# A change to a kernel

A Trainium2 kernel in raw Bass. Each change is traced through the code before it is run; then its result is given, and at the end why.

## The inputs

From the reference program:

~~~python
D_MODEL = 1024
BATCH = 1
SEQ = 1024
DEPTH = 2
GRID_W = 64
CTX_LEN = 256
CHUNK = 64
LN_EPS = 1e-5
GLA_WIDTH = D_MODEL // 2
GLA_HEADS = 4
GLA_DV = GLA_WIDTH // GLA_HEADS
GLA_DK = GLA_DV // 2
GLA_GATE_RANK = 16
GLA_GATE_NORM = 16.0
GLA_SIZES = (GLA_HEADS * GLA_DK, GLA_HEADS * GLA_DK, GLA_WIDTH, GLA_WIDTH, GLA_GATE_RANK, GLA_GATE_RANK)
GLA_COLS = sum(GLA_SIZES)
RWKV_WIDTH = D_MODEL // 2
RWKV_HEAD_DIM = 64
RWKV_HEADS = RWKV_WIDTH // RWKV_HEAD_DIM
RWKV_DECAY_RANK = 64
RWKV_ICLR_RANK = 64
RWKV_DECAY_SCALE = 0.6065306597
RWKV_GN_EPS = 64e-5
RWKV_SIZES = (RWKV_WIDTH, RWKV_WIDTH, RWKV_WIDTH, RWKV_WIDTH, RWKV_DECAY_RANK, RWKV_DECAY_RANK, RWKV_ICLR_RANK, RWKV_ICLR_RANK)
RWKV_COLS = sum(RWKV_SIZES)
EVEN_IN = GLA_COLS + RWKV_COLS
EVEN_OUT = GLA_WIDTH + RWKV_WIDTH
MLSTM_INNER = 2 * D_MODEL
MLSTM_HEADS = 4
MLSTM_DH = MLSTM_INNER // MLSTM_HEADS
QKV_BLOCK = 4
CONV_K = 3
kernel_name = 'hybrid_gla_rwkv7_mlstm_prefix_flow_block'
~~~

The reference program's inputs, by name, type and shape:

~~~text
x: float32 [1, 1024, 1024]
c: float32 [1, 1024]
ctx: float32 [1, 256, 1024]
c_ctx: float32 [1024]
mod_w: float32 [2, 1024, 3072]
mod_b: float32 [2, 3072]
ln_g: float32 [2, 1024]
ln_b: float32 [2, 1024]
e_w_in: float32 [1, 1024, 3872]
e_w_out: float32 [1, 1024, 1024]
gla_wa2_f: float32 [1, 16, 256]
gla_ba_f: float32 [1, 256]
gla_wa2_b: float32 [1, 16, 256]
gla_ba_b: float32 [1, 256]
gla_norm_g: float32 [1, 128]
rwkv_mu: float32 [1, 2304]
rwkv_w0_f: float32 [1, 512]
rwkv_ww2_f: float32 [1, 64, 512]
rwkv_w0_b: float32 [1, 512]
rwkv_ww2_b: float32 [1, 64, 512]
rwkv_a0_f: float32 [1, 512]
rwkv_wa2_f: float32 [1, 64, 512]
rwkv_a0_b: float32 [1, 512]
rwkv_wa2_b: float32 [1, 64, 512]
rwkv_k_k: float32 [1, 512]
rwkv_k_a: float32 [1, 512]
rwkv_r_k: float32 [1, 512]
rwkv_gn_g: float32 [1, 512]
rwkv_gn_b: float32 [1, 512]
o_w_in: float32 [1, 1024, 4096]
o_w_out: float32 [1, 2048, 1024]
ml_conv_w: float32 [1, 3, 3, 1, 2048]
ml_conv_b: float32 [1, 2048]
ml_wq: float32 [1, 512, 4, 4]
ml_wk: float32 [1, 512, 4, 4]
ml_wv: float32 [1, 512, 4, 4]
ml_wi_f: float32 [1, 6144, 4]
ml_bi_f: float32 [1, 4]
ml_wf_f: float32 [1, 6144, 4]
ml_bf_f: float32 [1, 4]
ml_wi_b: float32 [1, 6144, 4]
ml_bi_b: float32 [1, 4]
ml_wf_b: float32 [1, 6144, 4]
ml_bf_b: float32 [1, 4]
ml_norm_g: float32 [1, 2048]
ml_skip: float32 [1, 2048]
~~~

## The kernel

This version passes the check below. Parts that the changes do not touch are left out, as marked.

~~~python
from itertools import count as count_from
from contextlib import ExitStack, contextmanager
import numpy as np
import concourse.bass as bass
from concourse import mybir
F32 = mybir.dt.float32
F32R = mybir.dt.float32r
I32 = mybir.dt.int32
ALU = mybir.AluOpType
ACT = mybir.ActivationFunctionType
P = 128
D = 1024
CTX = 256
SEQ = 1024
T = CTX + SEQ
# ... lines 16 to 18 left out
CH = 128
NCH = T // CH
CTXCH = CTX // CH
# ... lines 22 to 33 left out
HEADS1 = 4
DH = 512
# ... lines 36 to 42 left out
    one = np.float32
# ... lines 44 to 60 left out
    at, n = {}, 0
    for k, v in constants().items():
        at[k] = (n, n + v.shape[1])
# ... lines 64 to 111 left out
GCOLS = 3 * D // GROUPS4
# ... lines 113 to 123 left out
        last = pe.transpose(G.PS[:, bank + i // 4, (i % 4) * P:(i % 4 + 1) * P], modrow[:, i * P:(i + 1) * P], G.c("ident"))
    return last
def mod_columns(dve, G, bank, layer):
    src = G.PS[:, bank:bank + 2, :].rearrange("p a b -> p (a b)")[:, 0:GCOLS].rearrange("p (i g r) -> p g i r", g=GROUPS4, r=32)
# ... lines 128 to 130 left out
    g, at, n, _ = GATE_PIECES[piece]
# ... lines 132 to 145 left out
def front_program(nc, A, G, xnat, hi, lo, w, wlr, win, modw, modb, modrow, gates_sb, full, rows, c_rows, cols1):
    PS = G.PS
# ... lines 148 to 153 left out
    sems = ("consts x_in c_in c_ps rows_in zeroed modb_in w0 w1 w2 w3 mod_k cols cols_sb cond_sb mod_ps mod_row vec_ps vec_sb gates_ps gate_row "
            "gate_ps gate_sb stored w_in small_in turned taken hi_ok lo_dve lo_pool")
    with phase(nc, sems) as (block, s):
# ... lines 157 to 195 left out
        def _(pe):
# ... lines 197 to 224 left out
            for n, (k, at, m) in enumerate(jobs):
# ... lines 226 to 230 left out
                if n == COLS_AT:
# ... lines 232 to 234 left out
                    for h in range(2):
                        turned = pe.transpose(PS[:, 0, P * (h + 1):P * (h + 1) + q], rows[0:q, 1 + h, :], G.c("ident")[0:q, 0:q])
# ... lines 237 to 320 left out
    PS = G.PS
# ... lines 322 to 365 left out
def project_split(pe, PS, bank, wh, wl, hh, hl, pieces, at=0):
# ... lines 367 to 373 left out
def flat(PS, bank, rows=P, n=T):
    return PS[0:rows, bank:bank + 3, :].rearrange("p a b -> p (a b)")[:, 0:n]
# ... lines 376 to 418 left out
def values_phase(nc, A, G, hi, lo, free, win, w, wh, wl, wvh, wvl, wlr):
# ... lines 420 to 423 left out
    PS = G.PS
    sems = ("w_in0 w_in1 first_hi first_lo hi_ok lo_pool lr_ps lg_ok m_in0 m_in1 mod_k zeroed modb_in mod_row vec_ps vec_sb gate_ps gate_sb "
            "v_ps v_sb v_out0 v_out1 small step")
    with phase(nc, sems) as (block, s):
        w_in, m_in, v_out = [s["w_in0"], s["w_in1"]], [s["m_in0"], s["m_in1"]], [s["v_out0"], s["v_out1"]]
        def part(q):
# ... lines 430 to 544 left out
def project_phase(nc, A, G, xnat, hi, lo, LW, LA):
    win = A.p["e_w_in"][0].rearrange("(k p) n -> p k n", p=P)
    with ExitStack() as ctx:
# ... lines 548 to 559 left out
        more = sb("pair_bufs", [P, 6, T])
        bufs = [free[:, (2 + i) * T:(3 + i) * T] for i in range(6)] + [more[:, i] for i in range(6)]
        sg, aa, rt, kt, (K, R, kk, khs) = bufs[0:2], bufs[2:4], bufs[4:6], bufs[6:8], bufs[8:12]
        wab = sb("w_pair_lr", [P, 2, P])
        PL = sb("PL", [P, 2, NCH])
        half, ka1 = sb("half", [P, 2]), sb("ka1", [P, 4])
        mus, keep = sb("mix_mus", [P, 18, 4]), sb("mix_keep", [P, 18])
        blk = sb("blocks_out", [P, NCH, 2, 32])
        PS = G.PS
# ... lines 569 to 585 left out
        last = len(TILES0) - 1
        sems = ("w_in0 w_in1 hi_ok lo_ok prod evicted mixed posted stored0 stored1 step consts lr_in k_in r_in v_in "
                "pp_ps by_act by_dve sq_ok c_ok ln_ok root e_ok pl_ok ready0 ready1 rk_ok kh_ok st0 st1 st_pl st_bonus pstep half_ok blk_st")
        with phase(nc, sems) as (block, s):
# ... lines 590 to 743 left out
            def _(act):
# ... lines 745 to 787 left out
                for n in range(last + 1):
# ... lines 789 to 793 left out
                    src = flat(PS, 3 * (n % 2))
# ... lines 795 to 836 left out
                        prep_step.add(dve.tensor_tensor_scan(o, G.c("ones"), x, 0.0, ALU.mult, ALU.add))
# ... lines 838 to 928 left out
def rwkv_units(nc, A, G):
    with ExitStack() as ctx:
# ... lines 931 to 936 left out
        G.cst_rwkv = sb("cst_rwkv", [P, G.ends[4] - G.ends[3]])
        U, Ut, tmp = sb("blocks", [P, 32, 32]), sb("blocks_t", [P, 32, 32]), sb("block_tmp", [P, 256])
        XQ, XE = sb("inv_first", [P, NCH, 64]), sb("inv_other", [P, NCH, 32])
# ... lines 940 to 947 left out
        PS = G.PS
        loads = " ".join(f"ld{c}" for c in range(NCH))
        sems = (loads + " consts once zero bx_ps bx_sb kx_ps kx_sb rk_sb nat_ps nat_sb z_ps z_sb rel_in inv_ok zt_ok zu_st zt_st x_in y32_ps y32_sb "
# ... lines 951 to 958 left out
        def part(c, at, d=0, n=P):
# ... lines 960 to 976 left out
        with phase(nc, sems) as (block, s):
# ... lines 978 to 1065 left out
            def _(pe):
# ... lines 1067 to 1111 left out
                def y32(n):
# ... lines 1113 to 1119 left out
                    for j in range(HC):
                        for h in range(2):
                            i = 2 * j + h
                            c = slots(n).start + j
                            for b in range(2):
                                for d in range(2):
                                    k1, k2 = PAIRED[d][b]
                                    first = XQ[block32(k1), i, 32 * (k1 % 2):32 * (k1 % 2) + 32] if b == d else XE[block32(k1), i]
                                    last = pe.matmul(PS[block32(k2), 0, 32 * i:32 * i + 32], N[block32(k1), 0, d, c, h, block32(k2)],
                                                     first, start=True, stop=True)
# ... lines 1130 to 1368 left out
                def root(p, i):
                    t, w = pieces(piece(p, i))
                    act.wait_ge(s["vr_ps"], 3 * p + i + 1)
                    act.activation(sq[:, t], PS[:, stat_bank(p, piece(p, i)), 0:w], ACT.Ln, scale=1.0 / 64, bias=eps[:]).then_inc(s["vr_sb"], 1)
                    if i == 2:
                        act.wait_ge(s["vr_sb"], 3 * (p + 1))
                        act.activation(sq[:], sq[:], ACT.Exp, scale=-0.5).then_inc(s["rt_ok"], 1)
# ... lines 1376 to 1577 left out
def gla_units(nc, A, G):
    with ExitStack() as ctx:
# ... lines 1580 to 1592 left out
        PS = G.PS
        TURNED = [(0, CTX), (CTX, T)]
        sems = ("zero bl_zero next_in third_bank s_zero eps_ok lgr_ok st_in0 st_in1 nat_in0 nat_in1 v_in0 v_in1 sg_in0 sg_in1 x_ps x_sb log_ok sum_ok a_ok turned begun ready scored merged "
# ... lines 1596 to 1617 left out
        SPANS = [(0, 8), (8, NCH)]
        SCORE_ORDER = [[8, 9, 0, 1, 2, 3, 4, 5, 6, 7], list(range(NCH))]
        def half(u):
# ... lines 1621 to 1625 left out
        def rows(d):
# ... lines 1627 to 1632 left out
        with phase(nc, sems) as (block, s):
# ... lines 1634 to 1686 left out
            def _(pe):
# ... lines 1688 to 1744 left out
                def turn(h):
                    pe.wait_ge(s["ready"], level_ready(h, NLEV))
                    pe.wait_ge(s["vr_sb"], 3 * (h + 1))
                    if h + 1 < GLA_HEADS:
                        pe.wait_ge(s["base_sb"], h + 2)
                    for j in range(3):
                        if j == 2:
                            pe.wait_ge(s["kn_sb"], 3 * h + 1)
                        for i, c in enumerate(chunks(j)):
                            last = pe.transpose(PS[:, prep_bank(j), i * P:(i + 1) * P], k[:, h % 2, c * CH:(c + 1) * CH], G.c("ident"))
                        last.then_inc(s["kn_ps"], 1)
# ... lines 1756 to 1797 left out
                def variance(h):
                    if h == GLA_HEADS - 1:
                        pe.wait_ge(s["ln_ok"], h)
                    for i in range(3):
                        t, m = piece(i)
                        pe.wait_ge(s["squared"], 3 * h + i + 1)
                        pe.matmul(PS[:, 3 + i, 0:m], G.c("ones"), sq[:, h % 2, t], start=True, stop=True).then_inc(s["var_ps"], 1)
# ... lines 1805 to 1837 left out
            def _(act):
                step = Steps(act, s["act_step"])
                def backward(h):
# ... lines 1841 to 1844 left out
                    for j, dst in enumerate((q, k)):
                        for lo, hi in TURNED:
                            act.activation(dst[rows(1), h % 2, lo:hi], nat[rows(1), h % 2, j, lo:hi][:, ::-1], ACT.Copy).then_inc(s["turned"], 1)
                def gate_in(h):
                    if h:
                        act.wait_ge(s["a_ok"], h)
# ... lines 1851 to 1857 left out
                def log_in(h):
                    act.activation(l[:], l[:], ACT.Ln, bias=G.c("ones")[:, 0:1]).then_inc(s["log_ok"], 1)
                def decays(h):
# ... lines 1861 to 1863 left out
                    act.activation(total(0), x[:], ACT.Exp, scale=1.0 / 16).then_inc(s["a_ok"], 1)
                def queries(h):
                    act.wait_ge(s["ready"], level_ready(h, NLEV))
                    if h == 0:
                        act.wait_ge(s["zero"], 4)
                    else:
                        act.wait_ge(s["o_ps"], 3 * h)
                    act.activation(qd[rows(0), 0], q[rows(0), h % 2], ACT.Copy).then_inc(s["qd_ok"], 1)
                    for lo, hi in TURNED:
                        act.activation(qd[rows(1), 1, lo:hi], q[rows(1), h % 2, lo:hi][:, ::-1], ACT.Copy).then_inc(s["qd_ok"], 1)
# ... lines 1874 to 1887 left out
                def blocks(h):
                    act.wait_ge(s["merged"], NF * (h + 1))
                    if h == 0:
                        act.wait_ge(s["zero"], 2)
# ... lines 1892 to 1899 left out
                def far(h):
                    act.wait_ge(s["scored"], level_scored(h, NF))
                    if h == 0:
                        act.wait_ge(s["zero"], 2)
# ... lines 1904 to 1921 left out
                def log_var(h):
                    act.wait_ge(s["var_ps"], 3 * h + 3)
                    act.activation(sq[:, h % 2], flat(PS, 3), ACT.Ln, scale=1.0 / P, bias=eps[:]).then_inc(s["ln_ok"], 1)
                def root(h):
                    act.wait_ge(s["ln_ok"], h + 1)
                    if h < GLA_HEADS - 1:
                        act.activation(sq[:, h % 2], sq[:, h % 2], ACT.Exp, scale=-0.5).then_inc(s["root"], 1)
                    else:
                        for i in range(3):
                            t, m = piece(i)
                            act.activation(sq[:, h % 2, t], sq[:, h % 2, t], ACT.Exp, scale=-0.5).then_inc(s["root"], 1)
# ... lines 1933 to 1974 left out
            def _(pool):
                pool.memset(AT[:, 0].rearrange("p d c t -> p (d c t)"), 0.0).then_inc(s["zero"], 1)
                pool.wait_ge(s["zero"], 1)
                pool.memset(AT[:, 1].rearrange("p d c t -> p (d c t)"), 0.0).then_inc(s["zero"], 1)
                pool.wait_ge(s["zero"], 2)
                pool.memset(qd[rows(1), 0], 0.0).then_inc(s["zero"], 1)
                pool.wait_ge(s["zero"], 3)
                pool.memset(qd[rows(0), 1], 0.0).then_inc(s["zero"], 1)
            @block.vector
            def _(dve):
# ... lines 1985 to 1989 left out
                def first(h):
                    dve.wait_ge(s["a_ok"], h + 1)
                    dve.wait_ge(s["turned"], 4 * (h + 1))
# ... lines 1993 to 2007 left out
                def merge(h, lv):
# ... lines 2009 to 2014 left out
                    dve.copy_predicated(BL[:, h % 2],
                                        G.c(f"parted{LEVELS[lv]}").bitcast(I32)[:, None, :].broadcast_to([P, 2 * NCH, BLK]),
                                        flat(PS, 0).rearrange("p (c t) -> p c t", t=BLK)).then_inc(s["merged"], 1)
# ... lines 2018 to 2074 left out
def out0_phase(nc, A, G, w_out, x_of, xnew, extra):
    with ExitStack() as ctx:
# ... lines 2077 to 2087 left out
        PS = G.PS
        def whole(buf, u):
            return buf[:, 2 * (u % 2):2 * (u % 2) + 2, :].rearrange("p a (k t) -> p (a k) t", t=P)
        sems = ("y_in0 y_in1 y_in2 y_in3 t_in0 t_in1 w_in0 w_in1 wh_ok wl_ok yh_ok yl_ok th_ok tl_ok row_in x_in0 x_in1 x_in2 used tile_used "
                "taken summed mean_ok root added stored step eps_ok extra_in")
        FIRST = 4
        with phase(nc, sems) as (block, s):
# ... lines 2095 to 2102 left out
            def _(sp):
# ... lines 2104 to 2122 left out
                for j in range(2, KT):
# ... lines 2124 to 2129 left out
                    if j == 3:
                        sp.dma_start(gate[:], A.gates_d[0:2].rearrange("g p n -> p g n")).then_inc(s["row_in"], 16)
                        for i, v in enumerate(("ln_g", "ln_b")):
                            sp.dma_start(ln[:, i], A.p[v][0:1, :].broadcast_to([P, D])).then_inc(s["row_in"], 16)
# ... lines 2134 to 2175 left out
            def _(dve):
                step = Steps(dve, s["step"])
                def take(n):
                    if n >= FIRST:
                        dve.wait_ge(s["tile_used"], n - FIRST + 1)
                        dve.wait_ge(s["added"], n - 3)
                    gt = gate[:, 1 if n < CTXCH else 0]
                    dve.tensor_tensor(r[:, n % 4], PS[:, 2 * (n % 4):2 * (n % 4) + 2, :].rearrange("p a b -> p (a b)"), gt,
                                      ALU.mult).then_inc(s["taken"], 1)
# ... lines 2185 to 2206 left out
                dve.wait_ge(s["row_in"], 48)
# ... lines 2208 to 2220 left out
                def root(n):
                    act.wait_ge(s["mean_ok"], n + 1)
                    if n >= 2:
                        act.wait_ge(s["added"], n - 1)
                    act.activation(rstd[:, n % 2, 0:1], mv[:, n % 2, 1:2], ACT.Sqrt, bias=eps[:]).then_inc(s["root"], 1)
# ... lines 2226 to 2253 left out
def out1_phase(nc, A, G, B, w_out, x_of, store):
    with ExitStack() as ctx:
# ... lines 2256 to 2269 left out
        PS = G.PS
# ... lines 2271 to 2275 left out
        def half(buf, u):
            a = 2 * ((u + 2) % 3)
            return buf[:, a:a + 2, :].rearrange("p a (k t) -> p (a k) t", t=P)
        sems = ("y_in0 y_in1 y_in2 y_in3 t_in0 t_in1 w_in0 w_in1 wh_ok wl_ok yh_ok yl_ok th_ok tl_ok row_in x_in0 x_in1 used half_used "
                "taken summed mean_ok root added stored0 stored1 stored2 step eps_ok")
        with phase(nc, sems) as (block, s):
# ... lines 2282 to 2290 left out
            def _(sp):
# ... lines 2292 to 2306 left out
                for k in range(2, NT1):
# ... lines 2308 to 2314 left out
                    if k == 6:
                        sp.dma_start(gate, A.gates_d[2]).then_inc(s["row_in"], 16)
                        for i, v in enumerate(("ln_g", "ln_b")):
                            sp.dma_start(ln[:, i], A.p[v][1:2, :].broadcast_to([P, D])).then_inc(s["row_in"], 16)
# ... lines 2319 to 2363 left out
            def _(dve):
                step = Steps(dve, s["step"])
                def take(n):
                    if n >= FIRST:
                        dve.wait_ge(s["half_used"], 2 * (n - FIRST + 1))
                    if n >= 3:
                        dve.wait_ge(stored[n % 3], 16 * (n // 3))
                    dve.tensor_tensor(r[:, n % 3], PS[:, 2 * (n % 4):2 * (n % 4) + 2, :].rearrange("p a b -> p (a b)"), gate,
                                      ALU.mult).then_inc(s["taken"], 1)
# ... lines 2373 to 2394 left out
                dve.wait_ge(s["row_in"], 48)
# ... lines 2396 to 2399 left out
            def _(act):
                def high(u):
                    act.wait_ge(t_in[u % 2], 16 * (u // 2 + 1))
                    slot_used(act, u)
                    act.activation(half(yh, u), raw_half(u), ACT.Copy).then_inc(s["th_ok"], 1)
                def root(n):
                    act.wait_ge(s["mean_ok"], n + 1)
                    if n >= 2:
                        act.wait_ge(s["added"], n - 1)
                    act.activation(rstd[:, n % 2, 0:1], mv[:, n % 2, 1:2], ACT.Sqrt, bias=eps[:]).then_inc(s["root"], 1)
# ... lines 2410 to 2435 left out
            def _(pool):
                for u in range(UNITS):
                    pool.wait_ge(s["th_ok"], u + 1)
                    slot_used(pool, u)
                    pool.tensor_tensor(half(yl, u), raw_half(u), half(yh, u).bitcast(F32), ALU.subtract).then_inc(s["tl_ok"], 1)
PADW = GRID_W + 2
QSCALE = float(DH) ** -0.5
def mlstm_inputs(nc, A, G, B):
    TILES = NT1
    with ExitStack() as ctx:
# ... lines 2446 to 2462 left out
        PS = G.PS
# ... lines 2464 to 2467 left out
        def high_part(eng, i, src=None):
            return eng.activation(wh[i][:], w[:, i] if src is None else src, ACT.Copy)
        def low_part(eng, i, src=None):
# ... lines 2471 to 2479 left out
        sems = ("zero w_in0 w_in1 hi_ok lo_ok bd_ok bdt_ps bdt_sb fold_ps fold_sb bqk_sb xm_ps xm_sb padded "
                "z_ps z_sb conv_ok xc_ok kh_ok kl_ok q_ps qh_ok ql_ok v_ps v_sb gate_ps gate_sb step z_st v_st0 v_st1 x_st0 x_st1 k_st q_st bias_in")
        with phase(nc, sems) as (block, s):
            w_in, v_st, x_st = [s["w_in0"], s["w_in1"]], [s["v_st0"], s["v_st1"]], [s["x_st0"], s["x_st1"]]
            @block.sync
            def _(sp):
                load_w(sp, 1, w_in[1])
                for t in range(TILES):
# ... lines 2488 to 2497 left out
                    sp.dma_start(B.xc_d[t], xc[:, t % 2, CTX:]).then_inc(x_st[t % 2], 16)
# ... lines 2499 to 2506 left out
                    if t == 0:
                        sp.wait_ge(s["zero"], 1)
# ... lines 2509 to 2518 left out
            def _(pe):
# ... lines 2520 to 2585 left out
                for g in range(GROUPS4):
                    rows = slice(32 * g, 32 * g + 32)
# ... lines 2588 to 2591 left out
            def _(act):
# ... lines 2593 to 2598 left out
                def x_out(t):
# ... lines 2600 to 2603 left out
                    else:
                        act.wait_ge(s["zero"], 1)
                    act.activation(padl[:, 1:ROWS + 1, 1:GRID_W + 1], flat(PS, 0)[:, CTX:].rearrange("p (r w) -> p r w", w=GRID_W), ACT.Copy)
                    act.activation(padc[:, 1:CTX + 1], flat(PS, 0)[:, 0:CTX], ACT.Copy).then_inc(s["padded"], 1)
                    if t >= 2:
                        act.wait_ge(s["gate_ps"], t - 1)
                    act.activation(xm[:, i], flat(PS, 0), ACT.Copy).then_inc(s["xm_sb"], 1)
                def turn(t):
                    act.wait_ge(s["bdt_ps"], t + 1)
                    act.activation(BDT.rearrange("p a b -> p (a b)"), PS[:, 7, 0:3 * P], ACT.Copy).then_inc(s["bdt_sb"], 1)
                turn(0)
                x_out(0)
                for t in range(TILES):
# ... lines 2617 to 2622 left out
                    act.activation(sz, flat(PS, 3)[:, 0:SEQ], ACT.Silu).then_inc(s["z_sb"], 1)
# ... lines 2624 to 2665 left out
            def _(dve):
# ... lines 2667 to 2689 left out
                dve.memset(padl[:].rearrange("p a b -> p (a b)"), 0.0).then_inc(s["zero"], 1)
                dve.wait_ge(s["zero"], 1)
# ... lines 2692 to 2723 left out
TQ = SEQ // P
# ... lines 2725 to 2727 left out
def mlstm_heads(nc, A, G, B):
# ... lines 2729 to 2731 left out
        both = [c, 0, 1]
# ... lines 2733 to 2750 left out
        return slot(1 - minor(c) if j in (0, 1, c) else (0 if j < c else 1), c, j) - merged_at(c)
    NG = NCH // 2
    AX = mybir.AxisListType.X
# ... lines 2754 to 2759 stand in the diff
            return ctx.enter_context(nc.sbuf_tensor(n, s, t))
        QH, QL = (sb(n, [P, 2, 4, PQ], F32R) for n in ("Q_hi", "Q_lo"))
        KH, KL = (sb(n, [P, 4, T], F32R) for n in ("K_hi", "K_lo"))
        vraw, sx = G.vraw, G.sx
        VH, VL = sb("V_hi", [P, NCH, 4 * P], F32R), sb("V_lo", [P, NCH, 4 * P], F32R)
        cols, floor = sb("head_cols", [P, 2, NCH, HEADS1, 2]), sb("floor", [P, 2, NCH, HEADS1])
        pcol = sb("head_params", [P, NT1, TILE_PARAMS])
        Mrow = sb("M_row", [P, 2, SEQ])
        sz = sb("sz_in", [P, 4, SEQ // 2])
# ... lines 2769 to 2771 left out
        sums, least = sb("weight_sums", [P, 2, 2, P]), sb("least", [P, 2, 2, P])
        dg = sb("diag_arg", [P, 2, 2, P])
        H = sb("H", [P, TQ, DH])
# ... lines 2775 to 2777 left out
        PS = G.PS
        def carve(t, pattern, i):
            return t[:].rearrange(pattern)[:, i * T:(i + 1) * T]
# ... lines 2781 to 2787 stand in the diff
            least_in = [s["least_in0"], s["least_in1"]]
            k_in, q_in = [s[f"k_in{g}"] for g in range(NG)], [s["q_in0"], s["q_in1"]]
            def low_values(eng, h):
                for kt in range(4):
                    q = slice(kt * P, kt * P + P)
                    eng.wait_ge(s["v_hi"], 4 * h + kt + 1)
                    eng.tensor_tensor(VL[:, :, q], vraw[:, kt], VH[:, :, q].bitcast(F32), ALU.subtract).then_inc(s["v_lo"], 1)
            def rows_in(eng, h):
                eng.dma_start(Mrow[:].rearrange("p d t -> p (d t)"),
                              B.M_d[h:h + 1].rearrange("o d t -> o (d t)").broadcast_to([P, 2 * SEQ])).then_inc(s["row_in"], 16)
            @block.sync
            def _(sp):
                def load_k(h, g):
# ... lines 2801 to 2803 left out
                    for dst, src in ((KH, B.kh_d), (KL, B.kl_d)):
                        sp.dma_start(dst[:, :, t].bitcast(F32), src[h * 4:h * 4 + 4, :, t].rearrange("k p t -> p k t")).then_inc(k_in[g], 16)
                def load_q(m):
# ... lines 2807 to 2809 left out
                    for dst, src in ((QH, B.qh_d), (QL, B.ql_d)):
                        sp.dma_start(dst[:, m % 2].bitcast(F32), src[h * 4:h * 4 + 4, :, i * PQ:i * PQ + PQ].rearrange("k p t -> p k t")).then_inc(q_in[m % 2], 16)
                def load_v(h):
                    for kt in range(4):
                        sp.dma_start(vraw[:, kt], B.v_d[h * 4 + kt]).then_inc(s["v_in"], 16)
# ... lines 2815 to 2822 left out
                def store(u):
                    sp.wait_ge(s["y_ok"], 4 * (u + 1))
                    sp.dma_start(half_rows(B.y_d, u), sx[:]).then_inc(s["stored"] if u + 1 < 2 * HEADS1 else G.y_last, 16)
                def load_next():
                    sp.wait_ge(s["v_lo"], 4 * HEADS1)
# ... lines 2828 to 2836 left out
                for g in range(EARLY, NG):
                    load_k(0, g)
                for d, rows in enumerate((gM[0:4], gl[64:68])):
# ... lines 2840 to 2846 stand in the diff
                load_q(1)
# ... lines 2848 to 2853 stand in the diff
                    load_q(m + 2)
                    if h + 1 < HEADS1:
# ... lines 2856 to 2861 left out
                    if h + 1 < HEADS1:
# ... lines 2863 to 2870 left out
                store(2 * HEADS1 - 1)
                sp.wait_ge(s["next_in"], 32)
# ... lines 2873 to 2890 stand in the diff
                    for g in gs:
                        x = NG * m + g
# ... lines 2893 to 2898 left out
                        for jj in range(2):
                            j = 2 * g + jj
                            out = PS[:, 4 + x % 4, jj * PQ:jj * PQ + PQ]
                            for kt in range(4):
                                kh, kl = KH[:, kt, j * P:(j + 1) * P], KL[:, kt, j * P:(j + 1) * P]
                                pe.matmul(out, kh, QH[:, m % 2, kt], start=(kt == 0), stop=False)
# ... lines 2905 to 2910 stand in the diff
                    for kt in range(4):
                        for i in range(4):
                            last = pe.transpose(PS[:, 4 + kt, i * P:(i + 1) * P], H[:, 4 * half + i, kt * P:(kt + 1) * P], G.c("ident"))
                        last.then_inc(s["turned"], 1)
                def den_sums(n):
                    c = n % TQ + CTXCH
# ... lines 2917 to 2919 left out
                    pe.matmul(PS[:, 2 + n % 2, 0:2 * P], G.c("ones"), sums[:, n % 2].rearrange("p d t -> p (d t)"), start=True, stop=True)
                    pe.matmul(PS[:, 2 + n % 2, 2 * P:2 * P + 1], sums[:, n % 2, 1 - minor(c)], G.c("ones")[:, 0:1],
                              start=True, stop=True).then_inc(s["den_ps"], 1)
                def values(n):
                    h, i = n // TQ, n % TQ
                    c = i + CTXCH
                    pe.wait_ge(s["w_hi"], n + 1)
                    pe.wait_ge(s["w_lo"], n + 1)
                    if i == 0:
                        pe.wait_ge(s["v_hi"], 4 * (h + 1))
                        pe.wait_ge(s["v_lo"], 4 * (h + 1))
                    if n >= 2:
                        pe.wait_ge(s["h_ok"], n - 1)
                    for j in range(NCH):
                        wh, wl = (x[n % 2][:, merged_slot(c, j)] for x in (WH, WL))
                        out = PS[:, n % 2, :]
                        pe.matmul(out, wh, VH[:, j], start=(j == 0), stop=False)
                        pe.matmul(out, wh, VL[:, j], start=False, stop=False)
                        last = pe.matmul(out, wl, VH[:, j], start=False, stop=(j == NCH - 1))
# ... lines 2939 to 2947 stand in the diff
                    den_sums(2 * m + 1)
                    if m + 1 < PAIRS:
                        scores(m + 1, range(EARLY), turns)
                    values(2 * m)
                    if m + 1 < PAIRS:
                        scores(m + 1, range(EARLY, NG), turns)
                    values(2 * m + 1)
                    if i == 2:
                        turn(h, 0, m + 2)
                        turns += 1
# ... lines 2958 to 2974 stand in the diff
                    c = i + CTXCH
                    if n >= 3:
                        act.wait_ge(s["w_lo"], n - 2)
                    if i == 0:
                        act.wait_ge(s["row_in"], 16 * (h + 1))
                    act.wait_ge(s["diag_ok"], 2 * n + 2)
                    for d in range(2):
                        for j in uses(d, c):
                            arg = dg[:, n % 2, d] if j == c else Mrow[:, d, i * P:(i + 1) * P]
                            last = act.activation(W[:, n % 3, slot(d, c, j)], arg, ACT.Exp, bias=cols[:, d, j, h, 0:1], scale=-1.0)
# ... lines 2985 to 2990 stand in the diff
                    act.dma_start(least[:, n % 2], B.F_d[h:h + 1, :, i * P:(i + 1) * P].broadcast_to([P, 2, P])).then_inc(least_in[n % 2], 16)
                def high(n):
                    at = merged_at(n % TQ + CTXCH)
# ... lines 2994 to 2998 left out
                    if n + 2 < STEPS:
                        least_rows(n + 2)
                def evict(n):
                    h, i = n // TQ, n % TQ
                    act.wait_ge(s["av_ps"], n + 1)
                    if h and i % 4 == 0:
                        act.wait_ge(s["turned"], 8 * (h - 1) + i + 4)
                    act.activation(H[:, i], PS[:, n % 2, :], ACT.Copy).then_inc(s["h_ok"], 1)
                def values(h):
                    act.wait_ge(s["v_in"], 64 * (h + 1))
                    if h:
                        act.wait_ge(s["av_ps"], TQ * h)
                        act.wait_ge(s["v_lo"], 4 * h)
                    for kt in range(4):
                        act.activation(VH[:, :, kt * P:kt * P + P], vraw[:, kt], ACT.Copy).then_inc(s["v_hi"], 1)
                act.activation(rs[:, 0, 0:1], G.c("ones")[:, 0:1], ACT.Exp)
                act.wait_ge(s["x_ok"], 1)
                gstep.link(act.activation(gl, gx, ACT.Abs))
                gstep.link(act.activation(gl, gl, ACT.Exp, scale=-1.0))
                act.activation(gl, gl, ACT.Ln, bias=G.c("ones")[:, 0:1]).then_inc(s["l_ok"], 1)
                act.activation(rs[:, 0, 1:2], G.c("ones")[:, 0:1], ACT.Exp)
# ... lines 3020 to 3033 stand in the diff
                least_rows(0)
                least_rows(1)
                for n in range(STEPS):
                    h, i = n // TQ, n % TQ
                    if n + 2 < STEPS:
                        decay(n + 2)
                    if i == 0 and h:
# ... lines 3041 to 3058 stand in the diff
                low_values(pool, 0)
                for n in range(STEPS):
# ... lines 3061 to 3065 left out
                    at = merged_at(n % TQ + CTXCH)
                    pool.tensor_tensor(WL[n % 2][:], W[:, n % 3, at:at + NCH], WH[n % 2][:].bitcast(F32), ALU.subtract).then_inc(s["w_lo"], 1)
            @block.vector
            def _(dve):
                step = Steps(dve, s["step"])
                gstep = Steps(dve, s["gstep"])
                def gates():
# ... lines 3073 to 3079 left out
                    gstep.publish(dve.tensor_scalar(gx[back, T - LRT + CTX:], PS[back, 0, LRT - 1:CTX - 1:-1], bias[back], None, ALU.add), s["x_ok"], 1)
                    gstep.add(dve.memset(gF, 0.0))
                    gstep.link(dve.memset(eps[:], EPS_LN))
                    dve.wait_ge(s["l_ok"], 1)
                    dve.wait_ge(s["zero"], 1)
                    for d in range(2):
                        f = slice(64 * d + 32, 64 * d + 36)
                        gstep.add(dve.scalar_tensor_tensor(gm[64 * d:64 * d + 4], gx[f], 0.0, gl[f], ALU.min, ALU.subtract))
                    gstep.wait()
                    gstep.link(dve.tensor_tensor_scan(gF[both], G.c("ones")[both, 0:1].broadcast_to([68, T]), gm[both], 0.0, ALU.mult, ALU.add))
                    gstep.publish(dve.tensor_tensor(ga[both], gx[both], gF[both], ALU.subtract), s["a_ok"], 1)
                    gstep.publish(dve.tensor_tensor_scan(gM[both], ga[both], ga[both], -3e38, ALU.max, ALU.max), s["rows_ok"], 1)
                    gstep.publish(dve.tensor_copy(gl[64:68, CTX:], gM[64:68, BACK[1]]), s["rows_ok"], 2)
                    gstep.add(dve.scalar_tensor_tensor(gx[32:36, CTX:], gF[0:4, CTX:], -1.0, gM[0:4, CTX:], ALU.mult, ALU.subtract))
                    gstep.publish(dve.scalar_tensor_tensor(gx[96:100, CTX:], gF[64:68, BACK[1]], -1.0, gM[64:68, BACK[1]], ALU.mult, ALU.subtract),
                                  s["rows_ok"], 3)
# ... lines 3096 to 3102 stand in the diff
                    if n >= 2:
                        dve.wait_ge(s["d_ok"], n - 1)
                    if i == 0:
                        dve.wait_ge(s["row_in"], 16 * (h + 1))
                    for d in range(2):
                        dve.tensor_tensor(dg[:, n % 2, d], Mrow[:, d, i * P:(i + 1) * P], G.c("neg")[:, d * P:(d + 1) * P],
                                          ALU.subtract).then_inc(s["diag_ok"], 1)
                def skip(u):
                    if u == 0:
                        dve.wait_ge(s["pcol_in"], 16)
                    dve.wait_ge(s["x_in"], 16 * (u + 1))
                    for kt in range(4):
                        dve.tensor_scalar(sx[:, kt], sx[:, kt], pcol[:, 4 * (u // 2) + kt, 11:12], None, ALU.mult).then_inc(s["skip_ok"], 1)
                def weigh(m, g, a):
# ... lines 3117 to 3120 left out
                    src = PS[:, 4 + x % 4, :].rearrange("p (j a t) -> p j a t", j=2, a=2)
# ... lines 3122 to 3142 left out
                def begin_sums(n):
# ... lines 3144 to 3150 left out
                    for d in range(2):
                        first = summed_early(d, c)[0]
# ... lines 3153 to 3174 left out
                def merge(n):
# ... lines 3176 to 3181 left out
                    if n == 0:
                        dve.wait_ge(s["floor_ok"], 1)
                    if h and i % 4 == 0:
                        dve.wait_ge(s["spread"], 2 * h + i // 4 - 1)
# ... lines 3186 to 3192 left out
                    part = w[:, span(b, c)]
                    step.link(dve.tensor_tensor(part, part, low[:, b][:, None, :].broadcast_to([P, part.shape[1], P]), ALU.mult))
                    mine, other = w[:, NCH * (1 - b):NCH * (1 - b) + 3], w[:, NCH * b:NCH * b + 3]
                    dve.tensor_tensor(mine, mine, other, ALU.add).then_inc(s["merged"], 1)
                def collect(n):
# ... lines 3198 to 3213 stand in the diff
                    dve.wait_ge(s["skip_ok"], 8 * h + 4 * half + 4)
                    for kt in range(4):
                        dve.wait_ge(s["turned"], 8 * h + 4 * half + kt + 1)
                        dve.scalar_tensor_tensor(sx[:, kt], PS[:, 4 + kt, :], pcol[:, 4 * h + kt, 10:11], sx[:, kt],
                                                 ALU.mult, ALU.add).then_inc(s["y_half"], 1)
                def finish(h, half):
                    dve.wait_ge(s["z_in"], 16 * (2 * h + half + 1))
                    for kt in range(4):
                        dve.wait_ge(s["y_half"], 8 * h + 4 * half + kt + 1)
                        dve.tensor_tensor(sx[:, kt], sx[:, kt], sz[:, kt], ALU.mult).then_inc(s["y_ok"], 1)
                gates()
                gate_columns()
                diag(0)
                diag(1)
                weigh_groups(0, range(EARLY))
                weigh_groups(0, range(EARLY, NG))
                diag(2)
                diag(3)
                for n in range(2):
                    begin_sums(n)
                for n in range(2):
                    end_sums(n)
                for m in range(PAIRS):
                    h, i = m // PAIRS1, m % PAIRS1
                    n0, n1 = 2 * m, 2 * m + 1
                    merge(n0)
                    if i == 0 and h:
# ... lines 3241 to 3246 stand in the diff
                    if m:
                        collect(n0 - 1)
# ... lines 3249 to 3257 stand in the diff
                    collect(n0)
                    for n in (n0 + 4, n1 + 4):
                        if n < STEPS:
# ... lines 3261 to 3263 left out
                    if i == 0 and h:
                        skip(2 * h - 1)
                    if m + 1 < PAIRS:
# ... lines 3267 to 3278 stand in the diff
def build(nc, inputs, out):
    A = Names()
    A.p = inputs
# ... lines 3282 to 3295 left out
    at, ends = const_layout()
    with ExitStack() as ctx:
        def sb(n, s):
            return ctx.enter_context(nc.sbuf_tensor(n, s, F32))
        G = Names()
        G.count = 0
        G.PS = ctx.enter_context(nc.psum_tensor("PS", [P, 8, 512], F32))
        G.ends = ends
        G.cst = sb("cst", [P, ends[0]])
# ... lines 3305 to 3315 left out
        G.c = const
        G.vc = sb("vc", [P, P])
        G.modc = sb("modc", [P, 2, 16, 2])
# ... lines 3319 to 3336 left out
        G.cst_late = sb("cst_late", [P, G.ends[1] - G.ends[0]])
        B.bias = sb("gate_bias", [P, 1])
        with ExitStack() as c1:
            B.gates = c1.enter_context(nc.sbuf_tensor("gates1", [P, LRT], F32))
            B.cols, B.wqkv, B.wg = (c1.enter_context(nc.sbuf_tensor(n, [P, NT1] + x, F32))
                                    for n, x in (("tile_cols", [TILE_PARAMS]), ("wqkv", [3, 4]), ("w_gates", [3, 4, 4])))
            def maps_in(eng, sem, part):
# ... lines 3344 to 3406 left out
~~~

## The check

Each version is built for the chip and then run in the instruction-level simulator with its race detector on. The run must end, and the outputs must be finite and agree with the reference within bounds. A version can fail by a data race, a semaphore race, a deadlock, NaN or inf, wrong values, a read of memory that it has not written, or a refusal by the build. The simulator fills memory that was never written with NaN and refuses most reads of bytes that still belong to an earlier tile.

## Change 1, to the kernel above

~~~diff
--- before.py
+++ after.py
@@ -2754,6 +2754,8 @@
     EARLY = 3
     CUT = 2 * EARLY
     STEPS, PAIRS = HEADS1 * TQ, HEADS1 * PAIRS1
+    LAST_SPAN = 2 * HEADS1
+    SPANS = [slice(4 * (k % 2), 4 * (k % 2) + 4) for k in range(LAST_SPAN - 1)] + [slice(4, 7), slice(7, 8)]
     BACK = [slice(CTX - 1, None, -1), slice(T - 1, CTX - 1, -1)]
     with ExitStack() as ctx:
         def sb(n, s, t=F32):
@@ -2781,7 +2783,7 @@
         gx, gl, gF = (carve(H, "p a b -> p (a b)", i) for i in range(3))
         ga, gM = (t[:].rearrange("p a b -> p (a b)")[:, 0:T] for t in (sx, sz))
         gm = carve(W, "p a b c -> p (a b c)", 0)
-        sems = ("zero x_ok l_ok a_ok ga_ok rows_ok gturned cols_ok m_st pcol_in floor_ok gstep gact_step "
+        sems = ("zero x_ok l_ok a_ok ga_ok rows_ok row_ps gturned cols_ok m_st pcol_in floor_ok gstep gact_step "
                 "f_ok f_st least_in0 least_in1 summed den_ps merged h_ok spread scaled row_in k_in0 k_in1 k_in2 k_in3 k_in4 q_in0 q_in1 v_in x_in z_in v_hi v_lo w_hi w_lo scored weighted early_done even_done d_ok diag_ok av_ps mean_ok root normed "
                 "turned skip_ok y_half y_ok step stored next_in")
         with phase(nc, sems) as (block, s):
@@ -2840,7 +2842,6 @@
                     sp.wait_ge(s["rows_ok"], d + 1)
                     sp.dma_start(B.M_d[:, d], rows[:, CTX:]).then_inc(s["m_st"], 16)
                 sp.wait_ge(s["m_st"], 32)
-                rows_in(sp, 0)
                 sp.wait_ge(s["f_ok"], 2)
                 for d in range(2):
                     sp.dma_start(B.F_d[:, d], gl[64 * d + 32:64 * d + 36, CTX:]).then_inc(s["f_st"], 16)
@@ -2848,6 +2849,7 @@
                 sp.dma_start(pcol[:], A.cols1_d.rearrange("k p j -> p k j")).then_inc(s["pcol_in"], 16)
                 sp.wait_ge(s["rows_ok"], 3)
                 sp.wait_ge(s["gturned"], 1)
+                sp.wait_ge(s["row_ps"], 2)
                 load_skip(0)
                 for h in range(HEADS1):
                     m = PAIRS1 * h
@@ -2873,18 +2875,26 @@
                 sp.wait_ge(s["stored"], 32 * HEADS1 - 16)
             @block.tensor
             def _(pe):
-                def gate_columns():
-                    for j, (srcs, first) in enumerate((((ga[0:4], gx[64:68]), 0), ((gx[32:36], gx[96:100]), CTXCH))):
-                        if j == 0:
-                            pe.wait_ge(s["a_ok"], 1)
-                            pe.wait_ge(s["ga_ok"], 2)
-                        else:
-                            pe.wait_ge(s["rows_ok"], 3)
-                        for d, src in enumerate(srcs):
-                            p = 64 * d + 32 * j
-                            for c in range(first, NCH):
-                                last = pe.transpose(PS[:, 2 * j + d, 4 * c:4 * c + 4], src[:, c * CH:(c + 1) * CH], G.c("ident")[p:p + 4, p:p + 4])
-                        last.then_inc(s["gturned"], 1)
+                def gate_columns(j):
+                    srcs, first = ((ga[0:4], gx[32:36])[j], (gx[64:68], gx[96:100])[j]), (0, CTXCH)[j]
+                    if j == 0:
+                        pe.wait_ge(s["a_ok"], 1)
+                        pe.wait_ge(s["ga_ok"], 2)
+                    else:
+                        pe.wait_ge(s["rows_ok"], 3)
+                    for d, src in enumerate(srcs):
+                        p = 64 * d + 32 * j
+                        for c in range(first, NCH):
+                            at = 4 * NCH * (2 * j + d) + 4 * c
+                            last = pe.transpose(PS[:, 7, at:at + 4], src[:, c * CH:(c + 1) * CH], G.c("ident")[p:p + 4, p:p + 4])
+                    last.then_inc(s["gturned"], 1)
+                def first_rows():
+                    for d, rows in enumerate((gM[0:1], gl[64:65])):
+                        pe.wait_ge(s["rows_ok"], d + 1)
+                        for i in range(2):
+                            last = pe.matmul(PS[:, 2 * d + i, :], G.c("ones")[64 * d:64 * d + 1, 0:P],
+                                             rows[:, CTX + 512 * i:CTX + 512 * i + 512], start=True, stop=True)
+                        last.then_inc(s["row_ps"], 1)
                 def scores(m, gs, turns):
                     h = m // PAIRS1
                     pe.wait_ge(q_in[m % 2], 32 * (m // 2 + 1))
@@ -2905,6 +2915,14 @@
                                 pe.matmul(out, kh, QL[:, m % 2, kt], start=False, stop=False)
                                 last = pe.matmul(out, kl, QH[:, m % 2, kt], start=False, stop=(kt == 3))
                         last.then_inc(s["scored"], 1)
+                def last_turn():
+                    for a, b in ((0, 3), (3, 4)):
+                        pe.wait_ge(s["normed"], STEPS - 4 + b)
+                        for kt in range(4):
+                            for i in range(a, b):
+                                last = pe.transpose(PS[:, 4 + kt, i * P:(i + 1) * P], H[:, 4 + i, kt * P:(kt + 1) * P], G.c("ident"))
+                            if b == 4:
+                                last.then_inc(s["turned"], 1)
                 def turn(h, half, scored):
                     pe.wait_ge(s["weighted"], NG * scored)
                     pe.wait_ge(s["normed"], TQ * h + 4 * half + 4)
@@ -2939,9 +2957,12 @@
                     last.then_inc(s["av_ps"], 1)
                 turns = 0
                 scores(0, range(EARLY), turns)
-                gate_columns()
+                gate_columns(0)
+                first_rows()
+                gate_columns(1)
+                pe.wait_ge(s["cols_ok"], 2)
                 scores(0, range(EARLY, NG), turns)
-                pe.wait_ge(s["cols_ok"], 2)
+                pe.wait_ge(s["row_in"], 16)
                 for m in range(PAIRS):
                     h, i = m // PAIRS1, m % PAIRS1
                     den_sums(2 * m)
@@ -2958,17 +2979,17 @@
                     if i == 0 and h:
                         turn(h - 1, 1, m + 2)
                         turns += 1
-                turn(HEADS1 - 1, 1, PAIRS)
+                last_turn()
             @block.scalar
             def _(act):
                 gstep = Steps(act, s["gact_step"])
-                def root(h, half):
-                    act.wait_ge(s["spread"], 2 * h + half + 1)
-                    t = slice(4 * half, 4 * half + 4)
+                def root(k):
+                    act.wait_ge(s["spread"], k + 1)
+                    t = SPANS[k]
                     act.activation(rs[:, 0, t], mv[:, t, 1], ACT.Sqrt).then_inc(s["root"], 1)
-                def normalize(h, half):
-                    act.wait_ge(s["scaled"], 2 * h + half + 1)
-                    for i in range(4 * half, 4 * half + 4):
+                def normalize(k):
+                    act.wait_ge(s["scaled"], k + 1)
+                    for i in range(SPANS[k].start, SPANS[k].stop):
                         act.activation(H[:, i], H[:, i], ACT.Identity, scale=rs[:, 0, i:i + 1], bias=rs[:, 1, i:i + 1]).then_inc(s["normed"], 1)
                 def decay(n):
                     h, i = n // TQ, n % TQ
@@ -2985,6 +3006,8 @@
                     last.then_inc(s["d_ok"], 1)
                     if i == TQ - 1 and h + 1 < HEADS1:
                         act.wait_ge(s["d_ok"], n + 1)
+                        if h == 0:
+                            act.wait_ge(s["m_st"], 32)
                         rows_in(act, h + 1)
                 def least_rows(n):
                     h, i = n // TQ, n % TQ
@@ -3020,14 +3043,17 @@
                 act.wait_ge(s["a_ok"], 1)
                 for t, u in ((slice(0, CTX), BACK[0]), (slice(CTX, T), BACK[1])):
                     act.activation(gx[64:68, t], ga[64:68, u], ACT.Copy).then_inc(s["ga_ok"], 1)
+                for d in range(2):
+                    act.wait_ge(s["row_ps"], d + 1)
+                    act.activation(Mrow[:, d], flat(PS, 2 * d, P, SEQ), ACT.Copy).then_inc(s["row_in"], 8)
                 act.wait_ge(s["rows_ok"], 3)
                 for d in range(2):
                     q = slice(64 * d + 32, 64 * d + 36)
                     act.activation(gl[q, CTX:], gx[q, CTX:], ACT.Exp).then_inc(s["f_ok"], 1)
-                values(0)
                 act.wait_ge(s["cols_ok"], 1)
                 decay(0)
                 decay(1)
+                values(0)
                 act.wait_ge(s["cols_ok"], 2)
                 act.activation(floor[:, :, CTXCH:], cols[:, :, CTXCH:, :, 1], ACT.Exp).then_inc(s["floor_ok"], 1)
                 act.wait_ge(s["f_st"], 32)
@@ -3041,18 +3067,20 @@
                         values(h)
                     high(n)
                     if i == 5:
-                        normalize(h, 0)
+                        normalize(2 * h)
                     if i == 1 and h:
-                        normalize(h - 1, 1)
+                        normalize(2 * h - 1)
                     if n:
                         evict(n - 1)
                     if i == 4:
-                        root(h, 0)
+                        root(2 * h)
                     if i == 0 and h:
-                        root(h - 1, 1)
+                        root(2 * h - 1)
+                root(LAST_SPAN - 1)
+                normalize(LAST_SPAN - 1)
                 evict(STEPS - 1)
-                root(HEADS1 - 1, 1)
-                normalize(HEADS1 - 1, 1)
+                root(LAST_SPAN)
+                normalize(LAST_SPAN)
             @block.gpsimd
             def _(pool):
                 pool.memset(gm, 0.0).then_inc(s["zero"], 1)
@@ -3096,7 +3124,8 @@
                 def gate_columns():
                     for j, first in ((0, 0), (1, CTXCH)):
                         dve.wait_ge(s["gturned"], j + 1)
-                        src = PS[:, 2 * j:2 * j + 2, 0:NCH * HEADS1].rearrange("p d (c h) -> p d c h", h=HEADS1)
+                        at = 2 * NCH * HEADS1 * j
+                        src = PS[:, 7, at:at + 2 * NCH * HEADS1].rearrange("p (d c h) -> p d c h", d=2, h=HEADS1)
                         dve.tensor_copy(cols[:, :, first:, :, j], src[:, :, first:]).then_inc(s["cols_ok"], 1)
                 def diag(n):
                     h, i = n // TQ, n % TQ
@@ -3198,16 +3227,16 @@
                     h, i = n // TQ, n % TQ
                     dve.wait_ge(s["h_ok"], n + 1)
                     step.link(dve.bn_stats(st[:, n % 2], H[:, i]))
-                    if i % 4 < 3:
+                    if i % 4 < 3 and n != STEPS - 2:
                         dve.bn_aggr(mv[:, i], st[:, n % 2]).then_inc(s["mean_ok"], 1)
                     else:
-                        t = slice(i - 3, i + 1)
+                        t = slice(i - 3, i + 1) if n < STEPS - 2 else SPANS[LAST_SPAN - (STEPS - 1 - n)]
                         step.publish(dve.bn_aggr(mv[:, i], st[:, n % 2]), s["mean_ok"], n + 1)
                         step.link(dve.scalar_tensor_tensor(den[:, t], den[:, t], EPS_LN, den[:, t], ALU.mult, ALU.mult))
                         dve.tensor_tensor(mv[:, t, 1], mv[:, t, 1], den[:, t], ALU.add).then_inc(s["spread"], 1)
-                def scales(h, half):
-                    t = slice(4 * half, 4 * half + 4)
-                    dve.wait_ge(s["root"], 2 * h + half + 1)
+                def scales(k):
+                    t = SPANS[k]
+                    dve.wait_ge(s["root"], k + 1)
                     step.link(dve.reciprocal(rs[:, 0, t], rs[:, 0, t]))
                     dve.scalar_tensor_tensor(rs[:, 1, t], mv[:, t, 0], -1.0, rs[:, 0, t], ALU.mult, ALU.mult).then_inc(s["scaled"], 1)
                 def take(h, half):
@@ -3241,6 +3270,8 @@
                         low_values(dve, h)
                     merge(n1)
                     if i == 3:
+                        if h + 1 == HEADS1:
+                            take(h, 0)
                         finish(h, 0)
                     if i == 1 and h:
                         finish(h - 1, 1)
@@ -3249,9 +3280,9 @@
                     if m + 1 < PAIRS:
                         weigh_groups(m + 1, range(EARLY))
                     if i == 2:
-                        scales(h, 0)
+                        scales(2 * h)
                     if i == 0 and h:
-                        scales(h - 1, 1)
+                        scales(2 * h - 1)
                     if m + 1 < PAIRS:
                         begin_sums(n0 + 2)
                         begin_sums(n1 + 2)
@@ -3267,12 +3298,13 @@
                         weigh_groups(m + 1, range(EARLY, NG))
                         end_sums(n0 + 2)
                         end_sums(n1 + 2)
-                    if i == 2:
+                    if i == 2 and h + 1 < HEADS1:
                         take(h, 0)
                     if i == 0 and h:
                         take(h - 1, 1)
+                scales(LAST_SPAN - 1)
                 collect(STEPS - 1)
-                scales(HEADS1 - 1, 1)
+                scales(LAST_SPAN)
                 skip(2 * HEADS1 - 1)
                 take(HEADS1 - 1, 1)
                 finish(HEADS1 - 1, 1)
~~~

### Trace

1. The hunks, in order.
- `LAST_SPAN` = 8; `SPANS` has nine slices: seven of four rows, then 4:7 and 7:8.
- New semaphore `row_ps`.
- SP loses `rows_in(sp, 0)`, a DMA into `Mrow` with `row_in` += 16.
- SP waits `row_ps` >= 2 before `load_skip(0)`.
- PE `gate_columns(j)` writes bank 7 in place of banks 0 to 3; new `first_rows` writes banks 0 to 3.
- New `last_turn` transposes `H[:, 4:8]` into banks 4 to 7 in two parts.
- PE order changes; it waits `cols_ok` >= 2 earlier and `row_in` >= 16.
- ACT `root` and `normalize` take a span index.
- ACT waits `m_st` >= 32 before `rows_in(act, 1)`.
- ACT copies banks 0 to 3 into `Mrow`, `row_in` += 8 twice; `values(0)` moves after `decay(1)`.
- The ACT tail runs two spans.
- DVE `gate_columns` reads bank 7; `collect` and `scales` use spans; the last head's `take(h, 0)` moves; the tail gains `scales(7)`.

2. Bank 7 layout. NCH = 1280/128 = 10. PE writes at `40 * (2j + d) + 4c`, highest column 120 + 36 + 3 = 159, inside 512. DVE reads `at = 80 * j`, 80 wide, as (d, c, h): d steps 40, c steps 4. The two agree. For j = 1 columns of c < 2 are unwritten, and `src[:, :, first:]` skips them. Does `scores(0, range(EARLY))` share the bank? It uses x = 0, 1, 2, banks 4, 5, 6, so bank 7 is free at that point.

3. Who uses bank 7, and when. PE program:
- `gate_columns(0)`: waits `a_ok` >= 1, `ga_ok` >= 2; 20 transposes into columns 0 to 79; `gturned` = 1.
- `first_rows()`: waits `rows_ok` >= 1, then >= 2; banks 0 to 3.
- `gate_columns(1)`: waits only `rows_ok` >= 3; 16 transposes into columns 88 to 119 and 128 to 159; `gturned` = 2.
- `pe.wait_ge(s["cols_ok"], 2)`.

DVE program: `gates()` publishes `rows_ok` = 3 as its last act. Then `gate_columns()` waits `gturned` >= 1 and copies `PS[:, 7, 0:80]`, `cols_ok` = 1.

Is that copy ordered against the j = 1 transposes? The copy waits for `gturned` >= 1 only. The transposes wait for `rows_ok` >= 3 only, which DVE raises before the copy. The `cols_ok` wait on PE stands after the transposes. `first_rows` adds waits on `rows_ok` 1 and 2, also earlier than the copy. So once `rows_ok` reaches 3, both are released together: DVE reads bank 7 on all 128 partitions while PE writes bank 7 on all 128 partitions. The columns are disjoint. The Trainium skill, "PSUM — Partial Sum Buffer", states that two engines on the same bank and quadrant collide even at different addresses, and that the guard must be by bank and quadrant. In the passing code j = 0 used banks 0, 1 and j = 1 used banks 2, 3, which kept the pair apart. The change removes that separation and adds no wait. This is a PSUM bank conflict on every schedule as far as ordering goes.

4. A second pair in bank 7. Within `gate_columns(0)`, d = 0 reads `ga[0:4]` from partition 0 and d = 1 reads `gx[64:68]` from partition 64, so they are different row tiles. Both now write bank 7 back to back; before, d chose the bank. The same page warns that TensorE writes from different row tiles of one tiling mode into one bank and quadrant also collide and need software synchronisation. No wait stands between the d loops. This is a further candidate of the same kind, met slightly earlier if it is flagged.

5. Bank 7 reuse by scores. `scores(0, range(3, 5))` uses x = 3, 4, banks 7 and 4. The moved `pe.wait_ge(s["cols_ok"], 2)` precedes it, and `cols_ok` = 2 follows the second copy. That reuse is closed.

6. `first_rows`. lhsT is `ones[64d:64d+1, 0:128]`, rhs is one partition, 512 wide, starting at partition 0 or 64 on both sides; the output is one full bank. `gM[0:1]` is published at `rows_ok` 1, `gl[64:65, CTX:]` at `rows_ok` 2, matching the waits. The d = 0 and d = 1 row tiles go to banks 0, 1 and 2, 3, so they are disjoint. DVE's reads of bank 0 in `gates()` precede `x_ok`, which precedes `l_ok` and `rows_ok`. The product broadcasts row 0, head 0, as the DMA from `M_d[0]` did. `gM` lives in `sz` and `ga` in `sx`; SP's new `row_ps` >= 2 wait holds `load_skip(0)` and later loads until PE has read them. The width of the `ones` constant is not printed.

7. `Mrow` and `row_in`. ACT waits `row_ps` >= d + 1 and reads `flat(PS, 2d, P, SEQ)`, the first 1024 columns, banks 2d and 2d + 1. The d = 0 copy overlaps PE writes to banks 2, 3 and 7 only. Two increments of 8 give 16, so `16 * (h + 1)` still holds: 16, then 32, 48, 64 from the DMAs. PE waits `row_in` >= 16 before `den_sums(0)` writes bank 2. The DMA `rows_in(act, 1)` comes after `d_ok` >= 8, long after both increments, and now waits `m_st` >= 32 for `M_d`. ACT's `gl[q, CTX:]` writes hit partitions 32:36 and 96:100, not 64. Whether the builder accepts compute and DMA increments on one semaphore is not shown.

8. `values(0)` after `decay(1)`. `decay(0)` waits `diag_ok` >= 2, raised by DVE after `cols_ok` = 2 and `row_in` >= 16; neither needs `v_hi`. Pool's `low_values(pool, 0)` simply waits longer. No cycle arises.

9. Tail counts. STEPS = 32. `spread`: n = 3, 7, ..., 27 give 7; n = 30 uses `SPANS[7]` = 4:7 and gives 8; n = 31 uses `SPANS[8]` = 7:8 and gives 9. `root(7)` waits 8, from `collect(30)`, which needs `evict(30)`, issued in trip n = 31 before it. `scales(7)` waits `root` 8, `normalize(7)` waits `scaled` 8, then `evict(31)` feeds `collect(31)`. The chain is acyclic. `normed` reaches 28, then 31, then 32, matching `STEPS - 4 + b` for b = 3, 4. `turned` gains four, total 32.

10. `last_turn` drops the waits of `turn`: `weighted`, and any in the left-out line. Banks 4 to 7 hold `turn(3, 0)` output read by `take(3, 0)`. That call now stands at i = 3 before `finish(3, 0)`, whose `y_half` waits confirm completion, and before `collect(30)`. `last_turn` waits `normed` >= 31, downstream of `collect(30)`, so the reads are done. In the second part DVE reads bank 4 + kt after its `turned` increment while PE writes later banks only. The final `weigh_groups` precede the same chain.

11. Weighing. Counts, shapes and the tail close. The fault that stands is step 3: an unordered DVE read and PE write in bank 7, early in `mlstm_heads`, with step 4 as a possible earlier instance of the same class. The forecast is a data race as a PSUM bank conflict; a pass would need the detector to judge by address alone.

Verdict before the run: it fails with a data race (chance of passing: 20 in 100).

### Result

The version failed with a data race.

~~~text
PsumBankConflict: PSUM bank conflict (core 0): PE WRITE(PS) and the earlier PE WRITE(PS) both use PSUM bank 7, partitions 0-31, and nothing orders them: the earlier instruction is PE instruction #11319 and engine PE is only synchronized with PE instructions through #11237. PSUM collision: two Tensor Engine matmuls from different row tiles (stationary operands at SBUF partitions 0 and 64, tiling mode 32x128) write the same PSUM bank quadrant (partitions 0-127 and 0-127) without ordering. The PE array runs different row tiles of one tiling mode concurrently; on trn2 this is NRT error 1004 (PSUM_COLLISION) at 4 or more fp32 columns per matmul and silently wrong sums at 1-2 columns.
Prior Instruction I-20953 :  PE Matmult out=[dt.float32@PS_set+3620:[[4096, 128], [1, 4]]] in=[dt.float32@cst_set:[[516, 4], [1, 4]], dt.float32@sx_in_set+1152:[[2048, 4], [1, 128]]] start_tensor_calc=True stop_tensor_calc=True is_transpose=True tile_size=(32, 128) tile_position=(0, 0) 
Current Instruction I-20954 :  PE Matmult out=[dt.float32@PS_set+3624:[[4096, 128], [1, 4]]] in=[dt.float32@cst_set+33088:[[516, 4], [1, 4]], dt.float32@H_set+262144:[[4096, 4], [1, 128]]] start_tensor_calc=True stop_tensor_calc=True is_transpose=True tile_size=(32, 128) tile_position=(64, 0) 
~~~

## Trying a fix

Step 4 found it: I-20953 reads `ga[0:4]` at tile_position (0, 0), I-20954 reads `gx[64:68]` at (64, 0), both into bank 7. Step 3's DVE read is the sibling. Each source needs its predecessor's completion; j = 1 also needs `cols_ok` >= 1, since banks 0 to 6 are taken.

~~~diff
--- before.py
+++ after.py
@@ -2849,5 +2849,5 @@
                 sp.dma_start(pcol[:], A.cols1_d.rearrange("k p j -> p k j")).then_inc(s["pcol_in"], 16)
                 sp.wait_ge(s["rows_ok"], 3)
-                sp.wait_ge(s["gturned"], 1)
+                sp.wait_ge(s["gturned"], 2)
                 sp.wait_ge(s["row_ps"], 2)
                 load_skip(0)
@@ -2883,10 +2883,13 @@
                     else:
                         pe.wait_ge(s["rows_ok"], 3)
+                        pe.wait_ge(s["cols_ok"], 1)
                     for d, src in enumerate(srcs):
+                        if j or d:
+                            pe.wait_ge(s["gturned"], 2 * j + d)
                         p = 64 * d + 32 * j
                         for c in range(first, NCH):
                             at = 4 * NCH * (2 * j + d) + 4 * c
                             last = pe.transpose(PS[:, 7, at:at + 4], src[:, c * CH:(c + 1) * CH], G.c("ident")[p:p + 4, p:p + 4])
-                    last.then_inc(s["gturned"], 1)
+                        last.then_inc(s["gturned"], 1)
                 def first_rows():
                     for d, rows in enumerate((gM[0:1], gl[64:65])):
@@ -3124,5 +3127,5 @@
                 def gate_columns():
                     for j, first in ((0, 0), (1, CTXCH)):
-                        dve.wait_ge(s["gturned"], j + 1)
+                        dve.wait_ge(s["gturned"], 2 * j + 2)
                         at = 2 * NCH * HEADS1 * j
                         src = PS[:, 7, at:at + 2 * NCH * HEADS1].rearrange("p (d c h) -> p d c h", d=2, h=HEADS1)
~~~

Each row tile now starts after the previous one has completed, and the j = 1 writes follow the DVE copy of j = 0. `gturned` runs 1 to 4; DVE waits for 2 and 4, SP for 2. The first copy needs nothing from j = 1, so no cycle arises. The risks are a left-out wait on `gturned` and a second fault in the new `row_in` increments or the tail, neither reached before. Chance of passing: 77 in 100.

The patched version passed the check.

The pass confirms that the patched lines satisfy the check, tail and `row_in` counts included; the patched version was not run on a chip. The patch cures the fault: completion waits order the four row tiles. It gives up the overlap of row tiles in bank 7, and of the j = 1 transposes with DVE's first copy. That no left-out line waits on `gturned` with the old counts rests on the pass, not on printed code. `cols_ok` >= 1 was not tested alone; beside it, the `gturned` >= 2 wait on PE adds no order.

## Why change 1 failed

The Trainium skill, "PSUM — Partial Sum Buffer", gives the rule: TensorE writes from different row tiles of one tiling mode must not run at the same time in one bank and quadrant, and software must order them. Before the change, `PS[:, 2 * j + d, ...]` gave each row tile its own bank. A chip can meet the fault too: each transpose writes 4 fp32 columns, the width at which that page reports error 1004.

The trace in hindsight. The trace led with a fault that the run did not report. Step 11 ranks the two wrongly in "The fault that stands is step 3" and understates in "a possible earlier instance": step 4's pair is unordered on every schedule and precedes `gate_columns(1)` on PE.

Step 3's fault stands in the code as well; the patched version removes it with the `cols_ok` >= 1 wait. The counts of steps 2 and 9 hold.

The patched version keeps `first_rows` and the `row_in` increments of 8, settling the doubts of steps 6 and 7 for build and simulator. Step 7's "banks 2, 3 and 7 only" rested on left-out waits. Step 10 is false in "any in the left-out line": `turn` is printed whole and has only the waits on `weighted` and `normed`.

To carry over. When a change packs PE outputs from separate PSUM banks into one bank, compare the start partitions of the stationary operands: writes from different row tiles of one tiling mode into one quadrant of the bank must be ordered by completion, because queue order is not enough. Then check every other engine's read or write of that bank and quadrant against the PE writes.
